# A change to a kernel

A Trainium2 kernel in raw Bass. Each change is traced through the code before it is run; then its result is given, and at the end why.

## The inputs

From the reference program:

~~~python
D_MODEL = 1024
BATCH = 1
SEQ = 512
DEPTH = 2
DEC_BATCH = 8
DEC_SEQ = 16
PAST_LEN = 256
CHUNK = 64
Q_BLOCK = 128
EPS = 1e-6
FOX_HEADS = 6
FOX_DIM = 64
FOX_W = FOX_HEADS * FOX_DIM
DSA_HEADS = 4
DSA_DIM = 64
DSA_W = DSA_HEADS * DSA_DIM
IDX_HEADS = 8
IDX_DIM = 32
TOPK_MAX = 256
MLA_HEADS = 6
MLA_Q_LORA = 256
MLA_KV_LORA = 128
MLA_NOPE = 64
MLA_ROPE = 32
MLA_V = 64
MLA_W = MLA_HEADS * MLA_V
ROPE_THETA = 10000.0
REL_BUCKETS = 32
REL_MAX_DIST = 128
D_FF = -(-8 * D_MODEL // (3 * 256)) * 256
IN_SPLITS = (FOX_W, FOX_W, FOX_W, FOX_HEADS,
             DSA_W, DSA_DIM, DSA_DIM, IDX_HEADS * IDX_DIM, IDX_DIM, IDX_HEADS,
             MLA_Q_LORA, MLA_KV_LORA, MLA_ROPE)
D_IN = sum(IN_SPLITS)
kernel_name = 'hybrid_streaming_encoder_step'
~~~

The reference program's inputs, by name, type and shape:

~~~text
x_prompt: float32 [1, 512, 1024]
x_sample: float32 [8, 16, 1024]
cache_fox_k: float32 [2, 8, 256, 6, 64]
cache_fox_v: float32 [2, 8, 256, 6, 64]
cache_fox_logf: float32 [2, 8, 256, 6]
cache_dsa_k: float32 [2, 8, 256, 64]
cache_dsa_v: float32 [2, 8, 256, 64]
cache_idx_k: float32 [2, 8, 256, 32]
cache_mla_ckv: float32 [2, 8, 256, 128]
cache_mla_kpe: float32 [2, 8, 256, 32]
rel_bias: float32 [32, 4]
norm_mix: float32 [2, 1024]
w_in: float32 [2, 1024, 2254]
fox_gq: float32 [2, 64]
fox_gk: float32 [2, 64]
fox_bf: float32 [2, 6]
dsa_gq: float32 [2, 64]
dsa_gk: float32 [2, 64]
idx_gk: float32 [2, 32]
mla_gqa: float32 [2, 256]
mla_wqb: float32 [2, 256, 576]
mla_gqn: float32 [2, 64]
mla_gqr: float32 [2, 32]
mla_gkv: float32 [2, 128]
mla_gkr: float32 [2, 32]
mla_wkvb: float32 [2, 128, 768]
mla_gkn: float32 [2, 64]
w_fox_out: float32 [2, 384, 1024]
w_dsa_out: float32 [2, 256, 1024]
w_mla_out: float32 [2, 384, 1024]
w_gate: float32 [2, 1024, 3072]
w_o: float32 [2, 1024, 1024]
norm_ffn: float32 [2, 1024]
w_ffn_in: float32 [2, 1024, 5632]
w_ffn_out: float32 [2, 2816, 1024]
~~~

## The kernel

This version passes the check below. Parts that the changes do not touch are left out, as marked.

~~~python
from contextlib import ExitStack
import concourse.bass as bass
from concourse import mybir
F32 = mybir.dt.float32
F32R = mybir.dt.float32r
BF16 = mybir.dt.bfloat16
ALU = mybir.AluOpType
ACT = mybir.ActivationFunctionType
AX = mybir.AxisListType
P = 128
D, DEPTH, SEQ, DECB, DECT, PAST = 1024, 2, 512, 8, 16, 256
FH, DH, MH, IH = 6, 4, 6, 8
HD, IDM, ROPE = 64, 32, 32
QL, KVL = 256, 128
DFF = 2816
TT = (SEQ + DECB * DECT) // P
PT_TILES = SEQ // P
NTOK = TT * P
HALF = NTOK // 2
KD = D // P
MD = HD + ROPE
EPS = 1e-6
K_PROMPT = min(256, SEQ // 4)
K_SAMPLE = min(256, (PAST + DECT) // 4)
PAD = -K_SAMPLE % 8
NEG, FILL, PICKED, PICK_AT, HUGE = -1e30, -3.0e38, -3.3e38, -3.2e38, 3.0e38
IDX_SCALE = float(IDM) ** -0.5 * float(IH) ** -0.5
GROUPS = [(1158, 384), (1542, 296), (0, 384), (384, 384), (768, 390), (1838, 416)]
FF_GROUPS = [8, 8, 6]
C_IN = 0
C_GATE = C_IN + 4 * len(GROUPS)
C_O = C_GATE + 4 * KD
C_FF = C_O + 8
CHUNKS = C_FF + sum(3 * k for k in FF_GROUPS)
CONST = {}
# ... lines 36 to 40 left out
NCONST = _at
MASK = {}
# ... lines 43 to 46 left out
NMASK = _at
GAIN = {}
# ... lines 49 to 53 left out
NGAIN = _at
FOX_ITEMS = [("fox", h, t) for h in range(FH) for t in range(PT_TILES)] + [("foxs", None, b) for b in range(DECB)]
MLA_ITEMS = [("mla", h, t) for h in range(MH) for t in range(PT_TILES)] + [("mlas", None, b) for b in range(DECB)]
DSA_ITEMS = [("dsa", h, t) for t in range(PT_TILES) for h in range(DH)] + [("dsas", None, b) for b in range(DECB)]
I_FOX, I_MLA, I_DSA = 0, len(FOX_ITEMS), len(FOX_ITEMS) + len(MLA_ITEMS)
ALL_ITEMS = FOX_ITEMS + MLA_ITEMS + DSA_ITEMS
N_ITEMS = len(ALL_ITEMS)
I_FOXS, I_MLAS, I_DSAS = I_MLA - DECB, I_DSA - DECB, N_ITEMS - DECB
IX_JOBS = [(t, h) for t in range(PT_TILES - 1, 0, -1) for h in range(IH)]
PICKS = [("s", r, r == (K_SAMPLE + PAD) // 8 - 1) for r in range((K_SAMPLE + PAD) // 8)] \
    + [(t, r, r == K_PROMPT // 8 - 1) for t in range(PT_TILES - 1, 0, -1) for r in range(K_PROMPT // 8)]
SIDE = [[] for _ in range(N_ITEMS + 4)]
# ... lines 66 to 85 left out
_ORDER = ("index_sum", "mlas_values", "mla_turn", "mlas_turn", "mla_norm", "mlas_norm", "mla_expand", "mlas_keys", "mla_latent",
# ... lines 87 to 89 left out
_JOBS_OF = {"mlas_values": 2, "mla_turn": 4, "mlas_turn": 2, "mla_expand": 4, "mlas_keys": 2, "mla_latent": 1,
            "mlas_latent": 1, "foxs": 3, "dsas_turn": 1, "index": 1}
JOB, JOBS = {}, 0
DSA_ORDER = [TT - 1] + list(range(PT_TILES))
# ... lines 94 to 99 left out
ROOT, ROOT_WIDTHS = {}, []
# ... lines 101 to 106 left out
RSLOT = 4
class Signal:
    def __init__(self, sem, per_layer=0, credit=0):
        self.sem, self.per_layer, self.credit = sem, per_layer, credit
    def at(self, layer, n):
        return layer * self.per_layer + (self.credit + n)
def build_program(nc, io):
    ctx = ExitStack()
    with ctx:
        def sig(name, per_layer=0, credit=0):
            return Signal(ctx.enter_context(nc.semaphore(name)), per_layer, credit)
        top = [704]
        def take(nbytes):
            at = top[0]
            top[0] += (nbytes + 31) // 32 * 32
            return at
        def place(name, shape, off, dt=F32):
            return nc.alloc_sbuf_tensor_at(name, shape, dt, offset=off)
# ... lines 125 to 180 left out
        x_sb = place("x_sb", [P, TT, D], r_x)
# ... lines 182 to 283 left out
        def cst(name, a=0, b=None, rows=P):
            at, w = CONST[name]
            return consts[0:rows, at + a:at + (w if b is None else b)]
        def msk(name, a=0, b=None, rows=P):
            at, w = MASK[name]
            return masks[0:rows, at + a:at + (w if b is None else b)]
        def gn(name):
            at, w = GAIN[name]
            return gains[:, at:at + w]
        ps = ctx.enter_context(nc.psum_tensor("ps", [P, 8, 512], F32))
        ident = cst("ident")
        STORED = 16 * TT
        chunk_landed = [sig(f"chunk_landed{k}", 16 * CHUNKS // 2) for k in range(2)]
        hi_made, lo_made, w_used = sig("hi_made", CHUNKS), sig("lo_made", CHUNKS, 2), sig("w_used", CHUNKS, 2)
# ... lines 298 to 306 left out
        tile_done, proj_out = sig("tile_done", row_groups * (TT - 1)), sig("proj_out", len(GROUPS) * TT)
        x_added = sig("x_added", (2 + 2 * len(FF_GROUPS)) * TT, TT)
# ... lines 309 to 330 left out
        def rows_bcast(ap, n):
            return bass.AP(tensor=ap.tensor, offset=ap.offset, ap=[list(ap.ap[0]), [0, n]] + [list(x) for x in ap.ap[1:]])
        def cols_bcast(ap, n):
            return bass.AP(tensor=ap.tensor, offset=ap.offset, ap=[list(x) for x in ap.ap] + [[0, n]])
        def stepped(ap, step, n):
            return bass.AP(tensor=ap.tensor, offset=ap.offset, ap=[list(ap.ap[0]), [step, n], list(ap.ap[-1])])
        def item_shape(i):
            kind, h, t = ALL_ITEMS[i]
            rows = {"foxs": 96, "mlas": 96, "dsas": DH * DECT}.get(kind, P)
            blocks = t + 1 if rows == P else PAST // P + 1
            return kind, h, t, rows, blocks, blocks * P
        def output_parts(i):
            kind, h, t, rows, _, _ = item_shape(i)
            bank = 4 + i % 2
            if rows == P:
                r = slice(HD * (h % 2), HD * (h % 2) + HD)
                return [(r, h // 2, slice(t * P, (t + 1) * P), ps[r, bank, 0:P])]
            pairs = rows // 32
            cols = slice(SEQ + DECT * t, SEQ + DECT * t + DECT)
            return [(slice(HD * e, HD * e + HD), slice(0, pairs), cols,
                     stepped(ps[HD * e:HD * e + HD, bank, DECT * e:DECT * e + DECT], 2 * DECT, pairs)) for e in range(2)]
        SCALE = {"fox": HD ** -0.5, "mla": MD ** -0.5, "dsa": HD ** -0.5}
# ... lines 353 to 356 left out
        def out_rows(name, layer, t):
            if t < PT_TILES:
                a = io["p_" + name]
                return a[layer, 0, t * P:(t + 1) * P]
            a = io["s_" + name]
            return a.rearrange("l b s h d -> l (b s) h d")[layer] if len(a.shape) == 5 else a.rearrange("l b s d -> l (b s) d")[layer]
        def norm_bank(q, j):
            return 2 + j % 3 if q else 6 + j % 2
        block = ctx.enter_context(nc.Block())
        def own_wait(eng, tick):
            eng.sem_inc(tick.sem, 1)
        @block.sync
        def _(sp):
            sp.dma_start(onehot[:, :], io["onehot"]).then_inc(tab_in.sem, 16)
            sp.dma_start(relb[:, :, :], io["rel_bias"]).then_inc(tab_in.sem, 16)
            for t in range(TT):
                sp.dma_start(x_sb[:, t, :], x_rows[t]).then_inc(x0_in.sem, 16)
            sp.dma_start(gnorm[:, :], io["norms"][0].partition_broadcast(P)).then_inc(gnorm_in.sem, 16)
            sp.dma_start(consts[:, :], io["consts"]).then_inc(const_in.sem, 16)
            for L in range(DEPTH):
                def chunk(c, slot, width=1024, layer=L):
                    sp.wait_ge(lo_made.sem, lo_made.at(layer, c - 1))
                    own_wait(sp, sp_tick)
                    sp.dma_start(raw[slot][:, 0:width], io["weights"][layer, c, :, 0:width]).then_inc(chunk_landed[slot].sem, 16)
                def store_x():
                    for t in range(TT):
                        sp.dma_start(y_rows[t], x_sb[:, t, :]).then_inc(y_out.sem, 16)
                if L == 0:
                    chunk(0, 0, 2 * GROUPS[0][1])
# ... lines 386 to 393 left out
                def past(name, b):
                    return io["cache_" + name][L, b].rearrange("(j p) n -> p j n", p=P)
                def all_past(name):
                    return io["cache_" + name][L].rearrange("b (j p) n -> p b j n", p=P)
# ... lines 398 to 482 left out
                for t in range(TT):
                    sp.dma_start(x_sb[:, t, :], y_rows[t]).then_inc(x_in.sem, 16)
                with sp.Fori(0, (C_O - C_GATE) // 2) as i:
                    for k in range(2):
# ... lines 487 to 497 left out
                if L + 1 < DEPTH:
                    chunk(0, 0, 2 * GROUPS[0][1], L + 1)
                    chunk(1, 1, 2 * GROUPS[0][1], L + 1)
                sp.wait_ge(x_added.sem, x_added.at(L, 8 * TT))
                own_wait(sp, sp_tick)
                store_x()
# ... lines 504 to 508 left out
        def _(pe):
            pe.sem_inc(w_used.sem, w_used.credit)
            pe.wait_ge(tab_in.sem, 32)
            for h in range(DH):
                for half in range(2):
                    mm = pe.matmul(ps[:, 2 * h + half, 0:HALF], relb[:, h, :], onehot[:, half * HALF:(half + 1) * HALF], start=True, stop=True)
            mm.then_inc(tab_done.sem, 1)
            pe.wait_ge(const_in.sem, 16)
            w_of = lambda slot: ((w_hi[slot], 0), (w_hi[slot], 1), (w_lo[slot], 0))
            for L in range(DEPTH):
                def norm_transposes(q, t):
                    pe.wait_ge(ln_xn.sem, ln_xn.at(L, TT * q + t + 1))
                    for half in range(2):
                        j = 2 * t + half
                        if j >= 3 - (q == 0):
                            pe.wait_ge(ln_lo.sem, ln_lo.at(L, 2 * TT * q + j - 1 - q))
                        for k in range(4):
                            last = pe.transpose(ps[:, norm_bank(q, j), k * P:(k + 1) * P],
                                                xn[:, t % 2, (4 * half + k) * P:(4 * half + k + 1) * P], ident)
                        last.then_inc(ln_tr.sem, 1)
                def row_chunk(c, slot, width, x_pair, k0, first, last, bank0, bank_free):
                    pe.wait_ge(lo_made.sem, lo_made.at(L, c + 1))
                    for t in range(TT):
                        if first:
                            bank_free(t)
                        for kk in range(2):
                            for n, (w, x) in enumerate(w_of(slot)):
                                mm = pe.matmul(ps[:, (bank0 + t) % 8, 0:width], x_pair[x][:, k0 + kk, t * P:(t + 1) * P],
                                               w[:, kk * width:(kk + 1) * width],
                                               start=first and kk == 0 and n == 0, stop=last and kk == 1 and n == 2)
                        if last and t < TT - 1:
                            mm.then_inc(tile_done.sem, 1)
                    mm.then_inc(w_used.sem, 1)
                h_pair, mix_pair, act_pair = (h_hi, h_lo), (mix_hi, mix_lo), (act_hi, act_lo)
                def column_tile(pair, slot, w0, nk, x_pair):
                    for kk in range(nk):
                        for n, (w, x) in enumerate(w_of(slot)):
                            for half in range(2):
                                mm = pe.matmul(ps[:, 2 * pair + half, 0:HALF],
                                               w[:, (w0 + kk) * P:(w0 + kk + 1) * P],
                                               x_pair[x][:, kk, half * HALF:(half + 1) * HALF],
                                               start=kk == 0 and n == 0, stop=kk == nk - 1 and n == 2)
                    return mm
                norm_transposes(0, 0)
                norm_transposes(0, 1)
                def proj_bank_free(n):
                    if n < TT:
                        if n + 2 < TT:
                            norm_transposes(0, n + 2)
                        pe.wait_ge(ln_lo.sem, ln_lo.at(L, 2 * n + 2))
                    if n >= 8:
                        pe.wait_ge(proj_out.sem, proj_out.at(L, n - 7))
# ... lines 561 to 564 left out
                def bank_of(j):
                    if j >= 2:
                        pe.wait_ge(tp_out.sem, tp_out.at(L, j - 1))
                    return 6 + j % 2
                def moved(j):
                    pe.wait_ge(tp_out.sem, tp_out.at(L, j))
                    own_wait(pe, pe_tick)
                def transposes(j, blocks):
                    bank = bank_of(j)
                    own_wait(pe, pe_tick)
                    for n, src in enumerate(blocks):
                        rows, cols = src.shape[0], src.shape[-1]
                        last = pe.transpose(ps[0:cols, bank, n * P:n * P + rows], src, cst("ident", 0, rows, rows))
                    last.then_inc(tp_done.sem, 1)
                def block(a, n):
                    return bass.AP(tensor=a.tensor, offset=a.offset + n * P, ap=[list(a.ap[0]), [1, P]])
                def scores(i):
# ... lines 582 to 621 left out
                    else:
# ... lines 623 to 629 left out
                        mm = pe.matmul(out, msk("rsel", HD * t, HD * (t + 1)), pen_streams[:, :], start=False, stop=True)
                    mm.then_inc(it_scores.sem, 1)
                def turn(i):
                    _, _, _, rows, blocks, _ = item_shape(i)
                    pe.wait_ge(it_norm.sem, it_norm.at(L, i + 1))
                    if i:
                        pe.wait_ge(it_pt.sem, it_pt.at(L, i))
                    if rows < 96:
                        own_wait(pe, pe_tick)
                    for j in range(blocks):
                        last = pe.transpose(ps[:, 3, j * P:j * P + rows], probs[0:rows, i % 3, j * P:(j + 1) * P],
                                            cst("ident", 0, rows, rows))
                    last.then_inc(it_tr.sem, 1)
                def values(i):
# ... lines 644 to 664 left out
                    if kind in ("foxs", "mlas"):
                        for pair in range(FH // 2):
                            for j in range(blocks):
# ... lines 668 to 671 left out
                                mm = pe.matmul(ps[:, bank, 32 * pair:32 * pair + 32], v, pt[:, j * P + 32 * pair:j * P + 32 * pair + 32],
                                               start=j == 0, stop=j == blocks - 1)
                    mm.then_inc(it_pv.sem, 1)
                def beside(kind, n):
                    if (kind, n) not in JOB:
# ... lines 677 to 696 left out
                    if kind == "mla_expand":
                        moved(JOB["mla_latent", n] + 1)
                        for half in range(2):
                            bank = bank_of(j + half)
                            for k in range(2):
                                mm = pe.matmul(ps[:, bank, 0:288], ct[:, s, k, :], wqb[:, k, 288 * half:288 * half + 288],
                                               start=k == 0, stop=k == 1)
                            mm.then_inc(tp_done.sem, 1)
                        for half in range(2):
                            bank = bank_of(j + 2 + half)
# ... lines 707 to 739 left out
                pe.wait_ge(masks_made.sem, 1)
                pe.wait_ge(proj_out.sem, proj_out.at(L, TT * (len(GROUPS) - 1)))
                pe.wait_ge(dsa_ready.sem, dsa_ready.at(L, TT))
                for t in DSA_ORDER:
# ... lines 744 to 771 left out
                for s in range(DECB + 2):
# ... lines 773 to 777 left out
                    if 1 <= s <= DECB:
# ... lines 779 to 782 left out
                        else:
                            pe.wait_ge(proj_out.sem, proj_out.at(L, TT * len(GROUPS)))
                        pe.matmul(ps[:, b % 2, 0:PAST], zi[:, b % 2, :], iktb[:, b % 2, :], start=True, stop=False)
                        pe.matmul(ps[:, b % 2, PAST:PAST + P], zi[:, b % 2, :], xt[:, 3, SEQ:NTOK], start=False, stop=True).then_inc(ix_done.sem, 1)
                    if s >= 2:
                        b = s - 2
# ... lines 789 to 811 left out
                with pe.Fori(0, KD // 2) as i:
                    for r in range(2):
                        n, p0 = 2 * i + r, 2 * r
                        c = C_GATE + 4 * n
                        G, Y = (p0 % 4, (p0 + 1) % 4, (p0 + 1) % 4), ((p0 + 2) % 4, (p0 + 3) % 4, p0 % 4)
                        for k in range(2):
                            pe.wait_ge(lo_made.sem, lo_made.at(L, c + k + 1))
                            pe.wait_ge(y_used.sem, y_used.at(L, 3 * n + k - 2))
                            column_tile(G[k], k, 0, KD, h_pair).then_inc(w_used.sem, 1)
                        pe.wait_ge(lo_made.sem, lo_made.at(L, c + 3))
                        pe.wait_ge(y_used.sem, y_used.at(L, 3 * n))
                        column_tile(Y[0], 0, 0, 3, at_fox).then_inc(y_done.sem, 1)
                        pe.wait_ge(gate_ready.sem, gate_ready.at(L, 3 * n))
                        column_tile(Y[1], 0, 3, 2, at_dsa).then_inc(y_done.sem, 1)
                        pe.wait_ge(gate_ready.sem, gate_ready.at(L, 3 * n + 1))
                        column_tile(Y[2], 0, 5, 3, at_mla).then_inc(w_used.sem, 1)
                        pe.wait_ge(lo_made.sem, lo_made.at(L, c + 4))
                        pe.wait_ge(gate_ready.sem, gate_ready.at(L, 3 * n + 2))
                        column_tile(G[2], 1, 0, KD, h_pair).then_inc(w_used.sem, 1)
                def mix_bank_free(n):
                    if n in (0, 2, 4):
                        pe.wait_ge(y_used.sem, y_used.at(L, 3 * KD - 2 + n // 2))
                    if n == 6:
                        pe.wait_ge(gate_ready.sem, gate_ready.at(L, 3 * KD))
                    if n >= 8:
                        pe.wait_ge(x_added.sem, x_added.at(L, n - 7))
                for og in range(2):
                    for k in range(4):
                        if og == 0:
                            pe.wait_ge(mix_ready.sem, mix_ready.at(L, 2 * k + 2))
                        row_chunk(C_O + 4 * og + k, k % 2, 512, mix_pair, 2 * k, k == 0, k == 3, TT * og,
                                  lambda t: mix_bank_free(TT * og + t))
                for t in range(TT):
                    norm_transposes(1, t)
                pe.wait_ge(ln_lo.sem, ln_lo.at(L, 4 * TT))
                c0, j0 = C_FF, 0
                for q, nk in enumerate(FF_GROUPS):
                    added = 2 * TT * (q + 1)
                    own_wait(pe, pe_tick)
                    with pe.Fori(0, nk // 2) as i:
                        for r in range(2):
                            c, jg = c0 + 4 * i + 2 * r, j0 + 2 * i + r
                            for u, used in ((0, silu_ready), (1, act_ready)):
                                pe.wait_ge(lo_made.sem, lo_made.at(L, c + u + 1))
                                pe.wait_ge(used.sem, used.at(L, jg - 1))
                                if q:
                                    pe.wait_ge(x_added.sem, x_added.at(L, added - 6 + 2 * (2 * r + u)))
                                column_tile((q + 2 * r + u) % 4, u, 0, KD, h_pair).then_inc(w_used.sem, 1)
                    c0, j0 = c0 + 2 * nk, j0 + nk
                    def act_bank_free(n):
                        if n == 0:
                            pe.wait_ge(act_ready.sem, act_ready.at(L, j0 - 1))
                        if n == 4:
                            pe.wait_ge(silu_ready.sem, silu_ready.at(L, j0))
                        if n >= 8:
                            pe.wait_ge(x_added.sem, x_added.at(L, added + n - 7))
                    for og in range(2):
                        for k in range(nk // 2):
# ... lines 870 to 876 left out
        def _(act):
            def copy(dst, src, scale=1.0):
                return act.activation(dst, src, ACT.Copy, scale=scale)
# ... lines 880 to 882 left out
            for L in range(DEPTH):
                def hi(c, slot, width=1024):
                    act.wait_ge(chunk_landed[slot].sem, chunk_landed[slot].at(L, 16 * landed_count(c, slot)))
                    act.wait_ge(w_used.sem, w_used.at(L, c - 1))
                    copy(w_hi[slot][:, 0:width], raw[slot][:, 0:width]).then_inc(hi_made.sem, 1)
                def landed_count(c, slot):
                    return (c - slot) // 2 + 1 if isinstance(c, int) else c_half[0]
                c_half = [None]
                def hi_loop(half, c, slot):
                    c_half[0] = half + 1
                    hi(c, slot)
                def norm_hi(q):
                    def mean_square(t):
                        if q or L:
                            act.wait_ge(x_added.sem, x_added.at(L, TT + t + 1 if q else t + 1 - TT))
                        if t:
                            act.wait_ge(ln_sum.sem, ln_sum.at(L, TT * q + t))
                        act.activation(x_squares[:, :], x_sb[:, t, :], ACT.Square, scale=D ** -0.5,
                                       accum_out=lnss[:, t:t + 1]).then_inc(ln_sum.sem, 1)
                    for t in range(3):
                        mean_square(t)
                    for j in range(2 * TT):
                        act.wait_ge(ln_tr.sem, ln_tr.at(L, 2 * TT * q + j + 1))
                        t, half = j // 2, j % 2
                        copy(h_hi[:, 4 * half:4 * half + 4, t * P:(t + 1) * P],
                             ps[:, norm_bank(q, j), :].rearrange("p (k n) -> p k n", k=4)).then_inc(ln_hi.sem, 1)
                        if half and t + 3 < TT:
                            mean_square(t + 3)
                        if q == 0 and j == 3:
                            hi(1, 1, 2 * GROUPS[0][1])
                hi(0, 0, 2 * GROUPS[0][1])
                norm_hi(0)
                if L == 0:
                    act.wait_ge(masks_in.sem, 16)
                    copy(masks[:, :], masks_f32[:, :]).then_inc(masks_made.sem, 1)
                act.wait_ge(y_out.sem, y_out.at(L, 0))
                proj = [lambda t: p_d[:, t, :], lambda t: p_i[:, t, :], lambda t: p_qk[:, t, 0:384],
                        lambda t: p_qk[:, t, 384:768], lambda t: p_v[:, t, :], lambda t: p_m[:, t, :]]
                for g, (_, width) in enumerate(GROUPS):
                    for k in range(4):
                        c = 4 * g + k + 1
                        if c > 1:
# ... lines 925 to 930 left out
                    for t in range(TT):
                        if t < TT - 1:
                            act.wait_ge(tile_done.sem, tile_done.at(L, 4 * g + t + 1))
                        else:
                            act.wait_ge(w_used.sem, w_used.at(L, 4 * g + 4))
                        copy(proj[g](t), ps[:, (TT * g + t) % 8, 0:width]).then_inc(proj_out.sem, 1)
                def move(j, make):
                    act.wait_ge(tp_done.sem, tp_done.at(L, j + 1))
                    make(ps[:, 6 + j % 2, :]).then_inc(tp_out.sem, 1)
                def heads_out(dst, n, kd, t, h0, scale=1.0):
                    return lambda b: copy(dst[0:kd, h0:h0 + n, t * P:t * P + P], b[0:kd, 0:n * P].rearrange("p (h c) -> p h c", h=n), scale)
                def as_blocks(b, n, rows=P):
                    return b[0:rows, 0:n * P].rearrange("p (k c) -> p k c", k=n)
                def exp(i):
                    kind, h, t, rows, blocks, width = item_shape(i)
                    s = i % 3
                    act.wait_ge(it_max.sem, it_max.at(L, i + 1))
                    if i >= 3:
                        act.wait_ge(it_tr.sem, it_tr.at(L, i - 2))
                    src = probs if kind[0:3] == "dsa" else ps
                    act.activation(probs[0:rows, s, 0:width], src[0:rows, s, 0:width], ACT.Exp, bias=mx[0:rows, s, 1:2],
                                   accum_out=mx[0:rows, s, 2:3]).then_inc(it_exp.sem, 1)
                def turned_out(i):
                    _, _, _, rows, blocks, _ = item_shape(i)
                    act.wait_ge(it_tr.sem, it_tr.at(L, i + 1))
                    if i >= 2:
                        act.wait_ge(it_pv.sem, it_pv.at(L, i - 1))
                    view = lambda a: a.rearrange("p (j r) -> p j r", r=P)[:, :, 0:rows]
                    copy(view(probs_t[:, i % 2, 0:blocks * P]), view(ps[:, 3, 0:blocks * P])).then_inc(it_pt.sem, 1)
                def normalise(i):
                    _, _, _, rows, blocks, width = item_shape(i)
                    act.wait_ge(it_sum.sem, it_sum.at(L, i + 1))
                    p = probs[0:rows, i % 3, 0:width]
                    copy(p, p, mx[0:rows, i % 3, 3:4]).then_inc(it_norm.sem, 1)
                def outputs_hi(i):
                    kind = item_shape(i)[0][0:3]
                    if i == 0:
                        act.wait_ge(store_fox.sem, store_fox.at(L, 3 * STORED))
                    if i == I_MLA:
                        act.wait_ge(store_mla.sem, store_mla.at(L, 2 * STORED))
                    act.wait_ge(it_pv.sem, it_pv.at(L, i + 1))
                    a_hi = {"fox": at_fox, "mla": at_mla, "dsa": at_dsa}[kind][0]
                    for r, pairs, cols, src in output_parts(i):
                        last = copy(a_hi[r, pairs, cols], src)
                    last.then_inc(it_hi.sem, 1)
                def beside(kind, n):
# ... lines 977 to 992 left out
                    if kind == "mla_expand":
                        act.wait_ge(sq_sum.sem, sq_sum.at(L, ROOT[kind, n]))
                        if n == 0:
                            act.wait_ge(ix_used.sem, ix_used.at(L, len(IX_JOBS)))
                            act.wait_ge(store_fox.sem, store_fox.at(L, 3 * STORED))
                        for half in range(2):
                            def q_parts(b):
                                copy(qa[:, s, 3 * half:3 * half + 3, :], b[:, 0:288].rearrange("p (h c) -> p h c", h=3))
                                return act.activation(sq_a[:, 288 * half:288 * half + 288], b[:, 0:288], ACT.Square)
                            move(j + half, q_parts)
                        def k_parts(b):
                            copy(ka[:, s, :, 0:HD], b[:, 0:384].rearrange("p (h c) -> p h c", h=MH))
                            return act.activation(sq_b[:, :], b[:, 0:384], ACT.Square)
# ... lines 1006 to 1017 left out
                        def new_keys(b):
                            copy(kn_mla[:, :, :], as_blocks(b, 3))
                            return copy(rope_new[:, :], b[0:ROPE, 384:512])
# ... lines 1021 to 1026 left out
                            def k_parts(b):
                                copy(k_mlas[:, s, m, :], b[:, 0:384])
                                return act.activation((sq_a, sq_b)[m][:, 0:384], b[:, 0:384], ACT.Square)
# ... lines 1030 to 1034 left out
                            def keys(b):
                                copy(ktbm[:, s, :, m * P:(m + 1) * P], as_blocks(b, 3))
                                return copy(rope_past[:, s, m * P:(m + 1) * P], b[0:ROPE, 384:512])
# ... lines 1038 to 1048 left out
                def gate_sums(b):
                    copy(fk_aug[:, :, :, HD], b[:, 0:PT_TILES * FH].rearrange("p (t h) -> p t h", t=PT_TILES), -1.0)
                    return copy(gate_new[:, :], b[0:FH, P:2 * P], -1.0)
                move(JOB["gate_sums", 0], gate_sums)
                move(JOB["weights", 0], lambda b: copy(w8[:, :], b[:, 0:DECB]))
                def fox_moves(t):
                    j = JOB["fox", t]
                    if t < PT_TILES:
                        move(j, heads_out(qt, 4, HD, t, 0, gcol[0:HD, 0:1]))
                        move(j + 1, heads_out(qt, 2, HD, t, 4, gcol[0:HD, 0:1]))
                        move(j + 2, heads_out(kt, 4, HD + 1, t, 0))
                        move(j + 3, heads_out(kt, 2, HD + 1, t, 4))
                    else:
                        move(j, lambda b: copy(qn_fox[:, :, :], as_blocks(b, 3), gcol[:, 0:1]))
                        move(j + 1, lambda b: copy(kn_fox[:, :, :], as_blocks(b, 3)))
# ... lines 1064 to 1087 left out
                act.wait_ge(it_out.sem, it_out.at(L, N_ITEMS))
                with act.Fori(0, KD // 2) as i:
                    for r in range(2):
                        n, c, half = 2 * i + r, C_GATE + 8 * i + 4 * r, C_GATE // 2 + 4 * i + 2 * r
                        for k in range(4):
                            hi_loop(half + (k + 1) // 2, c + k + 1, (k + 1) % 2)
                            if k != 2:
                                g = {0: 0, 1: 1, 3: 2}[k]
                                act.wait_ge(w_used.sem, w_used.at(L, c + k + 1))
                                act.wait_ge(y_used.sem, y_used.at(L, 3 * n + g - 2))
                                pair = {0: 2 * r, 1: 2 * r + 1, 3: 2 * r + 1}[k]
                                act.activation(halves(sg[:, g, :]), two(pair), ACT.Sigmoid).then_inc(gate_ready.sem, 1)
                with act.Fori(0, 2) as og:
                    for k in range(4):
                        hi_loop(C_O // 2 + 2 * og + (k + 1) // 2, C_O + 4 * og + k + 1, (k + 1) % 2)
                norm_hi(1)
                c0, j0 = C_FF, 0
                for q, nk in enumerate(FF_GROUPS):
                    with act.Fori(0, nk // 2) as i:
                        for r in range(2):
                            c, jg, half = c0 + 4 * i + 2 * r, j0 + 2 * i + r, c0 // 2 + 2 * i + r
                            hi_loop(half, c + 1, 1)
                            act.wait_ge(w_used.sem, w_used.at(L, c + 1))
                            act.wait_ge(act_ready.sem, act_ready.at(L, jg - 1))
                            act.activation(halves(sg[:, r, :]), two((q + 2 * r) % 4), ACT.Silu).then_inc(silu_ready.sem, 1)
                            hi_loop(half + 1, c + 2, 0)
                    c0, j0 = c0 + 2 * nk, j0 + nk
# ... lines 1115 to 1123 left out
        def _(pool):
# ... lines 1125 to 1128 left out
            for L in range(DEPTH):
                if L:
                    pool.wait_ge(w_used.sem, w_used.at(L, 0))
                pool.memset(wz[:, :, :], 0.0)
                pool.drain()
# ... lines 1134 to 1139 left out
                def norm_roots(q):
                    for t in range(TT):
                        pool.wait_ge(ln_sum.sem, ln_sum.at(L, TT * q + t + 1))
                        pool.tensor_tensor(lnss[:, t:t + 1], lnss[:, t:t + 1], eps[:, 0:1], ALU.add)
                        pool.drain()
                        pool.tensor_tensor(lnr[:, t:t + 1], lnss[:, t:t + 1], mhalf[:, 0:1], ALU.pow).then_inc(ln_root.sem, 1)
                norm_roots(0)
                for n, width in enumerate(ROOT_WIDTHS):
                    if n == 2 * TT:
                        pool.wait_ge(w_used.sem, w_used.at(L, C_GATE))
                        pool.wait_ge(h_saved.sem, h_saved.at(L, 32 * KD))
                        own_wait(pool, pool_tick)
# ... lines 1152 to 1163 left out
        def _(dve):
# ... lines 1165 to 1168 left out
                last = dve.tensor_copy(bvec[:, h, :].rearrange("p (a b) -> p a b", a=2), ps[:, 2 * h:2 * h + 2, 0:HALF])
            last.then_inc(tab_out.sem, 1)
            dve.wait_ge(x0_in.sem, 16 * TT)
            dve.wait_ge(const_made.sem, 1)
            for L in range(DEPTH):
                def step(ins):
                    dve.drain()
                    return ins
                def lo(c, slot, width=1024):
                    dve.wait_ge(hi_made.sem, hi_made.at(L, c + 1))
                    dve.tensor_tensor(w_lo[slot][:, 0:width], raw[slot][:, 0:width],
                                                   w_hi[slot][:, 0:width].bitcast(F32), ALU.subtract).then_inc(lo_made.sem, 1)
                def norm(q):
                    def rest(t):
                        for half in range(2):
                            j = 2 * t + half
                            dve.wait_ge(ln_hi.sem, ln_hi.at(L, 2 * TT * q + j + 1))
                            dst = slice(4 * half, 4 * half + 4), slice(t * P, (t + 1) * P)
                            dve.tensor_tensor(h_lo[:, dst[0], dst[1]], ps[:, norm_bank(q, j), :].rearrange("p (k n) -> p k n", k=4),
                                                         h_hi[:, dst[0], dst[1]].bitcast(F32), ALU.subtract).then_inc(ln_lo.sem, 1)
                    dve.wait_ge(gnorm_in.sem, gnorm_in.at(L, 16 * (q + 1)))
                    for t in range(TT):
                        dve.wait_ge(ln_root.sem, ln_root.at(L, TT * q + t + 1))
                        if t >= 2:
                            dve.wait_ge(ln_tr.sem, ln_tr.at(L, 2 * TT * q + 2 * t - 2))
                        dve.scalar_tensor_tensor(xn[:, t % 2, :], x_sb[:, t, :], lnr[:, t:t + 1], gnorm[:, :], ALU.mult, ALU.mult).then_inc(ln_xn.sem, 1)
                        if t:
                            rest(t - 1)
                    rest(TT - 1)
                lo(0, 0, 2 * GROUPS[0][1])
                norm(0)
                def mul(dst, a, b):
                    return dve.tensor_tensor(dst, a, b, ALU.mult)
                def roots_of(part, spans):
                    for a, b, k in spans:
                        v = ssq[:, ROOT[part] % RSLOT, a:b]
                        last = dve.tensor_scalar(v, v, k, EPS, ALU.mult, ALU.add)
                    last.then_inc(sq_sum.sem, 1)
                def sums_of(part, a, src, d):
                    n = src.shape[-1] // d
                    return dve.tensor_reduce(ssq[:, ROOT[part] % RSLOT, a:a + n], src.rearrange("p (h d) -> p h d", d=d), AX.X, ALU.add)
                def root_of(part, a, b):
                    return rsq[:, ROOT[part] % RSLOT, a:b]
                def rooted(part):
                    dve.wait_ge(sq_root.sem, sq_root.at(L, ROOT[part] + 1))
                def rope(dst, src, n, t):
                    a, b = ropet[:, 0, 0:n, :], ropet[:, 1, 0:n, :]
                    half = ROPE // 2
                    mul(a, src, rows_bcast(cst("cos", ROPE * t, ROPE * t + ROPE), n))
                    mul(b[:, :, 0:half], src[:, :, half:ROPE], rows_bcast(cst("sin", ROPE * t, ROPE * t + half), n))
                    step(mul(b[:, :, half:ROPE], src[:, :, 0:half], rows_bcast(cst("sin", ROPE * t + half, ROPE * t + ROPE), n)))
                    return dve.tensor_tensor(dst, a, b, ALU.add)
                def dsa_sums(t):
                    if t == 0:
                        dve.wait_ge(proj_out.sem, proj_out.at(L, 2 * TT))
                    mul(sq_a[:, 0:320], p_d[:, t, 0:320], p_d[:, t, 0:320])
                    step(mul(sq_a[:, 320:352], p_i[:, t, 256:288], p_i[:, t, 256:288]))
                    sums_of(("dsa", t), 0, sq_a[:, 0:320], HD)
                    step(sums_of(("dsa", t), 5, sq_a[:, 320:352], IDM))
                    roots_of(("dsa", t), [(0, 5, 1.0 / HD), (5, 6, 1.0 / IDM)])
                def dsa_norm(t):
                    rooted(("dsa", t))
                    q = p_d[:, t, 0:256].rearrange("p (h d) -> p h d", d=HD)
                    mul(q, q, cols_bcast(root_of(("dsa", t), 0, 4), HD))
                    k, ik, iw = p_d[:, t, 256:320], p_i[:, t, 256:288], p_i[:, t, 288:296]
                    dve.scalar_tensor_tensor(k, k, root_of(("dsa", t), 4, 5), gn("dgk"), ALU.mult, ALU.mult)
                    dve.tensor_scalar(iw, iw, IDX_SCALE, None, ALU.mult)
                    step(dve.scalar_tensor_tensor(ik, ik, root_of(("dsa", t), 5, 6), gn("igk"), ALU.mult, ALU.mult))
                    dve.tensor_copy(bkrep[:, t, :, :], rows_bcast(k, 2))
                    step(dve.tensor_copy(ikrep[:, t, :, :], rows_bcast(ik, 4))).then_inc(dsa_ready.sem, 1)
                def fox_sums(t):
                    if t == 0:
                        dve.wait_ge(proj_out.sem, proj_out.at(L, 4 * TT))
                    mul(sq_a[:, 0:384], p_qk[:, t, 0:384], p_qk[:, t, 0:384])
                    step(mul(sq_b[:, :], p_qk[:, t, 384:768], p_qk[:, t, 384:768]))
                    sums_of(("fox", t), 0, sq_a[:, 0:384], HD)
                    step(sums_of(("fox", t), FH, sq_b[:, :], HD))
                    roots_of(("fox", t), [(0, 12, 1.0 / HD)])
                def fox_norm(t):
                    rooted(("fox", t))
                    qk = p_qk[:, t, :].rearrange("p (h d) -> p h d", d=HD)
                    step(mul(qk, qk, cols_bcast(root_of(("fox", t), 0, 2 * FH), HD)))
                LATENT = ((0, QL, "gqa"), (QL, QL + KVL, "gkv"), (QL + KVL, QL + KVL + ROPE, "gkr"))
                def latent_sums(t):
                    if t == 0:
                        dve.wait_ge(proj_out.sem, proj_out.at(L, 6 * TT))
                    for n, (a, b, g) in enumerate(LATENT):
                        last = dve.tensor_tensor_reduce(sq_a[:, a:b], p_m[:, t, a:b], p_m[:, t, a:b], 1.0 / (b - a), EPS,
                                                        ALU.mult, ALU.add, ssq[:, ROOT["latent", t] % RSLOT, n:n + 1])
                    step(last.then_inc(sq_sum.sem, 1))
                def latent_norm(t):
                    rooted(("latent", t))
                    for n, (a, b, g) in enumerate(LATENT):
                        last = dve.scalar_tensor_tensor(p_m[:, t, a:b], p_m[:, t, a:b], root_of(("latent", t), n, n + 1), gn(g), ALU.mult, ALU.mult)
                    step(last)
                    rope(kpe[:, t:t + 1, :], p_m[:, t:t + 1, QL + KVL:QL + KVL + ROPE], 1, t).then_inc(latent_ready.sem, 1)
                    dve.drain()
# ... lines 1266 to 1285 left out
                dve.scalar_tensor_tensor(logf[:, :, :], z, 0.0, lf_t[:, 3], ALU.min, ALU.subtract).then_inc(lf_log.sem, 1)
                dve.wait_ge(w_used.sem, w_used.at(L, C_GATE))
                dve.wait_ge(h_saved.sem, h_saved.at(L, 32 * KD))
                for t in range(TT):
# ... lines 1290 to 1318 left out
                dve.tensor_copy(sdec[:, PAD:PAD + PAST], ps[:, 5, 0:PAST])
                step(dve.tensor_tensor(sdec[:, PAD + PAST:PAD + PAST + P], ps[:, 5, PAST:PAST + P], cst("fdec"), ALU.add)).then_inc(sdec_made.sem, 1)
                def maxima(i):
                    kind, h, t, rows, blocks, width = item_shape(i)
# ... lines 1323 to 1333 left out
                    if kind == "dsa" and t:
                        step(dve.tensor_tensor_reduce(src, src, pen[:, t - 1, 0:width], 1.0, -HUGE, ALU.add, ALU.max, mx[0:rows, s, 0:1]))
                        dve.tensor_scalar(mx[0:rows, s, 1:2], mx[0:rows, s, 0:1], -1.0, None, ALU.mult).then_inc(it_max.sem, 1)
                    else:
                        dve.tensor_reduce(mx[0:rows, s, 1:2], src, AX.X, ALU.max, negate=True).then_inc(it_max.sem, 1)
                def reciprocal(i):
                    rows = item_shape(i)[3]
                    dve.wait_ge(it_exp.sem, it_exp.at(L, i + 1))
                    dve.reciprocal(mx[0:rows, i % 3, 3:4], mx[0:rows, i % 3, 2:3]).then_inc(it_sum.sem, 1)
                def outputs(i):
                    kind, h, t, rows, blocks, _ = item_shape(i)
                    dve.wait_ge(it_hi.sem, it_hi.at(L, i + 1))
                    a_hi, a_lo = {"fox": at_fox, "mla": at_mla, "dsa": at_dsa}[kind[0:3]]
                    for r, pairs, cols, src in output_parts(i):
                        last = dve.tensor_tensor(a_lo[r, pairs, cols], src, a_hi[r, pairs, cols].bitcast(F32), ALU.subtract)
                    last.then_inc(it_out.sem, 1)
                def own_queries(dst, src, b):
                    for e in range(2):
                        r = slice(HD * e, HD * e + HD)
                        pairs = src.shape[1]
                        last = dve.tensor_copy(stepped(dst[r, DECT * e:DECT * e + DECT], 96 + 2 * DECT if pairs == 3 else 2 * DECT, pairs),
                                               src[r, :, SEQ + DECT * b - (NTOK - src.shape[2]):SEQ + DECT * b - (NTOK - src.shape[2]) + DECT])
                    return last
                def beside(kind, n):
                    s = n % 2
                    if kind == "index_sum":
                        t, h = IX_JOBS[n]
                        w = (t + 1) * P
                        acc, scale = pen[:, t - 1, 0:w], p_i[:, t, 288 + h:289 + h]
                        dve.wait_ge(tp_out.sem, tp_out.at(L, JOB["index", n] + 1))
                        if h == 0:
                            last = dve.tensor_scalar(acc, relu[:, s, 0:w], scale, None, ALU.mult)
# ... lines 1366 to 1443 left out
                with dve.Fori(0, KD // 2) as i:
                    for r in range(2):
# ... lines 1446 to 1455 left out
                        dve.tensor_tensor(acc, acc, term, ALU.add)
                        lo(c + 4, 0)
                        dve.drain()
                        dve.wait_ge(gate_ready.sem, gate_ready.at(L, 3 * n + 3))
                        dve.wait_ge(w_used.sem, w_used.at(L, c + 3))
                        mul(halves(term), halves(sg[:, 2, :]), two(2 * r % 4)).then_inc(y_used.sem, 1)
                        dve.wait_ge(y_used.sem, y_used.at(L, 3 * n + 3))
                        dve.tensor_tensor(acc, acc, term, ALU.add)
                        dve.drain()
                        dve.tensor_copy(mix_hi[:, n, :], acc)
                        dve.drain()
                        dve.tensor_tensor(mix_lo[:, n, :], acc, mix_hi[:, n, :].bitcast(F32), ALU.subtract).then_inc(mix_ready.sem, 1)
                def add_rows(og, index, c, bank0):
                    for t in range(TT):
                        if t < TT - 1:
                            dve.wait_ge(tile_done.sem, tile_done.at(L, index + t + 1))
                        else:
                            dve.wait_ge(w_used.sem, w_used.at(L, c + 1))
                        x = x_sb[:, t, bass.ds(og * 512, 512)]
                        dve.tensor_tensor(x, x, ps[:, (bank0 + t) % 8, :], ALU.add).then_inc(x_added.sem, 1)
                dve.wait_ge(x_in.sem, x_in.at(L, 16 * TT))
                own_wait(dve, dve_tick)
                for og in range(2):
                    for k in range(4):
                        lo(C_O + 4 * og + k + 1, (k + 1) % 2)
                    add_rows(og, 4 * len(GROUPS) + 4 * og, C_O + 4 * og + 3, TT * og)
                norm(1)
                c0, j0, d0 = C_FF, 0, 4 * len(GROUPS) + 8
                for q, nk in enumerate(FF_GROUPS):
                    with dve.Fori(0, nk // 2) as i:
                        for r in range(2):
                            c, j = c0 + 4 * i + 2 * r, 2 * i + r
                            lo(c + 1, 1)
                            lo(c + 2, 0)
                            dve.wait_ge(silu_ready.sem, silu_ready.at(L, j0 + j + 1))
                            dve.wait_ge(w_used.sem, w_used.at(L, c + 2))
                            mul(halves(ff_act[:, :]), halves(sg[:, r, :]), two((q + 2 * r + 1) % 4))
                            dve.drain()
                            dve.tensor_copy(act_hi[:, j, :], ff_act[:, :])
# ... lines 1495 to 1503 left out
                    c0, d0 = c0 + nk, d0 + 8
                dve.wait_ge(x_added.sem, x_added.at(L, 8 * TT))
def shape_constants():
    import numpy as np
# ... lines 1508 to 1512 left out
    pos = np.concatenate([np.arange(SEQ), PAST + np.tile(np.arange(DECT), DECB)]).reshape(TT, P)
# ... lines 1514 to 1539 left out
    def rows(c0, mat, widths):
        k = mat.shape[1] // (2 * P)
        for a, width in widths:
            for n in range(k):
                part = mat[:, 2 * P * n:2 * P * (n + 1), a:a + width].reshape(DEPTH, 2, P, width)
                w[:, c0, :, 0:2 * width] = part.transpose(0, 2, 1, 3).reshape(DEPTH, P, 2 * width)
                c0 += 1
    def column(c, mat, n):
        w[:, c] = mat[:, :, P * n:P * (n + 1)].reshape(DEPTH, KD, P, P).transpose(0, 2, 1, 3).reshape(DEPTH, P, 1024)
# ... lines 1549 to 1567 left out
OUTPUTS = [("y_prompt", (1, SEQ, D)), ("y_sample", (DECB, DECT, D))] + [
# ... lines 1569 to 1572 left out
def kernel(**inputs):
# ... lines 1574 to 1593 left out
    io = {n: nc.dram_tensor(f"in_{n}", a.shape, F32, kind="ExternalInput").ap() for n, a in arrays.items()}
    for n, shape in OUTPUTS:
        io[n] = nc.dram_tensor(f"out_{n}", shape, F32, kind="ExternalOutput").ap()
    io["bias_rows"] = nc.dram_tensor("bias_rows", (DH, P, NTOK), F32, kind="Internal").ap()
    io["h_parts"] = nc.dram_tensor("h_parts", (2, P, KD, NTOK), F32, kind="Internal").ap()
# ... lines 1599 to 1602 left out
~~~

## The check

Each version is built for the chip and then run in the instruction-level simulator with its race detector on. The run must end, and the outputs must be finite and agree with the reference within bounds. A version can fail by a data race, a semaphore race, a deadlock, NaN or inf, wrong values, a read of memory that it has not written, or a refusal by the build. The simulator fills memory that was never written with NaN and refuses most reads of bytes that still belong to an earlier tile.

## Change 1, to the kernel above

~~~diff
--- before.py
+++ after.py
@@ -539,6 +539,21 @@
                         if last and t < TT - 1:
                             mm.then_inc(tile_done.sem, 1)
                     mm.then_inc(w_used.sem, 1)
+                def row_chunk_pair(c, width, x_pair, k0, bank0, between):
+                    for slot in range(2):
+                        pe.wait_ge(lo_made.sem, lo_made.at(L, c + slot + 1))
+                    for t in range(TT):
+                        between(t)
+                        for slot in range(2):
+                            for kk in range(2):
+                                for n, (w, x) in enumerate(w_of(slot)):
+                                    mm = pe.matmul(ps[:, (bank0 + t) % 8, 0:width], x_pair[x][:, k0 + 2 * slot + kk, t * P:(t + 1) * P],
+                                                   w[:, kk * width:(kk + 1) * width],
+                                                   start=False, stop=slot == 1 and kk == 1 and n == 2)
+                            if t == TT - 1:
+                                mm.then_inc(w_used.sem, 1)
+                        if t < TT - 1:
+                            mm.then_inc(tile_done.sem, 1)
                 h_pair, mix_pair, act_pair = (h_hi, h_lo), (mix_hi, mix_lo), (act_hi, act_lo)
                 def column_tile(pair, slot, w0, nk, x_pair):
                     for kk in range(nk):
@@ -836,12 +851,16 @@
                     if n >= 8:
                         pe.wait_ge(x_added.sem, x_added.at(L, n - 7))
                 for og in range(2):
-                    for k in range(4):
+                    for k in range(4 - 2 * og):
                         if og == 0:
                             pe.wait_ge(mix_ready.sem, mix_ready.at(L, 2 * k + 2))
                         row_chunk(C_O + 4 * og + k, k % 2, 512, mix_pair, 2 * k, k == 0, k == 3, TT * og,
                                   lambda t: mix_bank_free(TT * og + t))
-                for t in range(TT):
+                def norm_between(t):
+                    if t >= 3:
+                        norm_transposes(1, t - 3)
+                row_chunk_pair(C_O + 6, 512, mix_pair, 4, TT, norm_between)
+                for t in range(2, TT):
                     norm_transposes(1, t)
                 pe.wait_ge(ln_lo.sem, ln_lo.at(L, 4 * TT))
                 c0, j0 = C_FF, 0
@@ -908,8 +927,11 @@
                              ps[:, norm_bank(q, j), :].rearrange("p (k n) -> p k n", k=4)).then_inc(ln_hi.sem, 1)
                         if half and t + 3 < TT:
                             mean_square(t + 3)
-                        if q == 0 and j == 3:
-                            hi(1, 1, 2 * GROUPS[0][1])
+                        if j == 3:
+                            if q == 0:
+                                hi(1, 1, 2 * GROUPS[0][1])
+                            else:
+                                hi(C_FF, 0)
                 hi(0, 0, 2 * GROUPS[0][1])
                 norm_hi(0)
                 if L == 0:
@@ -1097,9 +1119,8 @@
                                 act.wait_ge(y_used.sem, y_used.at(L, 3 * n + g - 2))
                                 pair = {0: 2 * r, 1: 2 * r + 1, 3: 2 * r + 1}[k]
                                 act.activation(halves(sg[:, g, :]), two(pair), ACT.Sigmoid).then_inc(gate_ready.sem, 1)
-                with act.Fori(0, 2) as og:
-                    for k in range(4):
-                        hi_loop(C_O // 2 + 2 * og + (k + 1) // 2, C_O + 4 * og + k + 1, (k + 1) % 2)
+                for c in range(C_O + 1, C_FF):
+                    hi(c, c % 2)
                 norm_hi(1)
                 c0, j0 = C_FF, 0
                 for q, nk in enumerate(FF_GROUPS):
@@ -1178,7 +1199,7 @@
                     dve.wait_ge(hi_made.sem, hi_made.at(L, c + 1))
                     dve.tensor_tensor(w_lo[slot][:, 0:width], raw[slot][:, 0:width],
                                                    w_hi[slot][:, 0:width].bitcast(F32), ALU.subtract).then_inc(lo_made.sem, 1)
-                def norm(q):
+                def norm(q, added=None):
                     def rest(t):
                         for half in range(2):
                             j = 2 * t + half
@@ -1187,11 +1208,18 @@
                             dve.tensor_tensor(h_lo[:, dst[0], dst[1]], ps[:, norm_bank(q, j), :].rearrange("p (k n) -> p k n", k=4),
                                                          h_hi[:, dst[0], dst[1]].bitcast(F32), ALU.subtract).then_inc(ln_lo.sem, 1)
                     dve.wait_ge(gnorm_in.sem, gnorm_in.at(L, 16 * (q + 1)))
+                    if q:
+                        for t in range(3):
+                            added(t)
                     for t in range(TT):
                         dve.wait_ge(ln_root.sem, ln_root.at(L, TT * q + t + 1))
                         if t >= 2:
                             dve.wait_ge(ln_tr.sem, ln_tr.at(L, 2 * TT * q + 2 * t - 2))
                         dve.scalar_tensor_tensor(xn[:, t % 2, :], x_sb[:, t, :], lnr[:, t:t + 1], gnorm[:, :], ALU.mult, ALU.mult).then_inc(ln_xn.sem, 1)
+                        if q and t + 3 < TT:
+                            added(t + 3)
+                        if q and t == 3:
+                            lo(C_FF, 0)
                         if t:
                             rest(t - 1)
                     rest(TT - 1)
@@ -1465,21 +1493,24 @@
                         dve.tensor_copy(mix_hi[:, n, :], acc)
                         dve.drain()
                         dve.tensor_tensor(mix_lo[:, n, :], acc, mix_hi[:, n, :].bitcast(F32), ALU.subtract).then_inc(mix_ready.sem, 1)
+                def add_row(og, index, c, bank0, t):
+                    if t < TT - 1:
+                        dve.wait_ge(tile_done.sem, tile_done.at(L, index + t + 1))
+                    else:
+                        dve.wait_ge(w_used.sem, w_used.at(L, c + 1))
+                    x = x_sb[:, t, bass.ds(og * 512, 512)]
+                    dve.tensor_tensor(x, x, ps[:, (bank0 + t) % 8, :], ALU.add).then_inc(x_added.sem, 1)
                 def add_rows(og, index, c, bank0):
                     for t in range(TT):
-                        if t < TT - 1:
-                            dve.wait_ge(tile_done.sem, tile_done.at(L, index + t + 1))
-                        else:
-                            dve.wait_ge(w_used.sem, w_used.at(L, c + 1))
-                        x = x_sb[:, t, bass.ds(og * 512, 512)]
-                        dve.tensor_tensor(x, x, ps[:, (bank0 + t) % 8, :], ALU.add).then_inc(x_added.sem, 1)
+                        add_row(og, index, c, bank0, t)
                 dve.wait_ge(x_in.sem, x_in.at(L, 16 * TT))
                 own_wait(dve, dve_tick)
-                for og in range(2):
-                    for k in range(4):
-                        lo(C_O + 4 * og + k + 1, (k + 1) % 2)
-                    add_rows(og, 4 * len(GROUPS) + 4 * og, C_O + 4 * og + 3, TT * og)
-                norm(1)
+                for k in range(4):
+                    lo(C_O + k + 1, (k + 1) % 2)
+                add_rows(0, 4 * len(GROUPS), C_O + 3, 0)
+                for c in range(C_O + 5, C_FF):
+                    lo(c, c % 2)
+                norm(1, lambda t: add_row(1, 4 * len(GROUPS) + 4, C_O + 7, TT, t))
                 c0, j0, d0 = C_FF, 0, 4 * len(GROUPS) + 8
                 for q, nk in enumerate(FF_GROUPS):
                     with dve.Fori(0, nk // 2) as i:
~~~

### Trace

1. The diff, hunk by hunk.
- PE, `row_chunk_pair`: two chunks per token tile, `start=False`, banks `(bank0 + t) % 8`. `between(t)` runs before tile t's matmuls. `w_used` is incremented twice at t = TT-1, and `tile_done` at t < TT-1.
- PE, output projection: og = 1 runs only k = 0, 1 through `row_chunk`. The pair then takes chunks C_O+6 and C_O+7, with `norm_transposes(1, t - 3)` inside at t = 3, 4. The following loop covers t = 2..4.
- ACT, `norm_hi`: for q = 1, `hi(C_FF, 0)` runs at j = 3.
- ACT: the `Fori` over og becomes static `hi(c, c % 2)` for C_O+1..C_FF-1.
- DVE, `norm`: takes `added`, calls it for t = 0..2 up front and for t+3 inside the loop, and runs `lo(C_FF, 0)` at t = 3.
- DVE: `add_row` is split out. The og = 1 adds move into `norm(1, ...)`, and lo runs for C_O+5..C_FF-1.

2. Constants. TT = (512 + 128)/128 = 5. C_GATE = 24, C_O = 24 + 32 = 56, C_FF = 64, CHUNKS = 64 + 66 = 130. `w_used` has credit 2, given by PE at its start, so `w_used.at(L, n)` means that n chunks of the layer are used.

3. Are the pair's matmul indices right? c = 62 and k0 = 4, so `k0 + 2 * slot + kk` gives 4, 5 for chunk 62 and 6, 7 for chunk 63. The replaced calls had k0 = 2k with k = 2, 3, which is the same. Banks (5 + t) % 8 are 5, 6, 7, 0, 1, as for chunks 60 and 61. Chunk 60 has `first` true, so each bank's group is opened there; the pair continues with `start=False` and stops at slot 1, kk 1, n 2. The norm transposes go to banks 2, 3, 4, outside those five, so they clear no written bits there. This closes.

4. Do weight counts still match? ACT runs hi for 57..63, with slots 1, 0, 1, 0, 1, 0, 1. `landed_count(63, 1)` = 32, and `landed_count(64, 0)` = 33; the old loop gave 28 + 2 + 2 + 1 = 33 for chunk 64. `hi(63, 1)` waits for `w_used.at(L, 62)`, met once chunk 61 is used. DVE runs lo 57..60, the five og = 0 adds, then lo 61, 62, 63. The pair's waits are `lo_made.at(L, 63)` and `at(L, 64)`, both produced before DVE enters `norm(1)`. The pair can start.

5. `tile_done` for og = 1: the index is 28, so `add_row` at t = 0..3 waits for 29..32. Chunks 60 and 61 have `last` false and give none. The pair gives one after each of t = 0..3. The counts match.
For t = 4, `add_row` waits for `w_used.at(L, c + 1)` with c = 63, that is 64. Chunk 63 gives that only after the pair's last matmul at t = 4.

6. First trips. PE runs the pair's t = 0, 1, 2 with no norm work. DVE runs `added(0)`, `added(1)`, `added(2)`, raising `x_added` to n = 6, 7, 8. ACT's `mean_square(0)` waits for `x_added.at(L, 6)` and proceeds. Pool's root for t = 0 follows. DVE at loop t = 0 waits for `ln_root`, writes `xn[:, 0]` and increments `ln_xn` to 6. The `gnorm_in` wait precedes all this; the SP lines that feed it are left out.

7. PE at pair t = 3. `norm_between(3)` calls `norm_transposes(1, 0)`, which waits for `ln_xn.at(L, 6)`, met in step 6. For j = 0, 1 the test `j >= 3 - (q == 0)` is j >= 3, false. The transposes go to banks 2 and 3. Those banks held og = 0 tiles 2 and 3, and DVE read them in `add_rows(0, ...)` before writing xn. Then tile 3's matmuls run and `tile_done` reaches 32.
DVE meanwhile is in `added(3)`, which waits for 32. It called this after the xn write, so there is no cycle here. At t = 0 it makes no `rest` call.

8. PE at pair t = 4. `norm_between(4)` calls `norm_transposes(1, 1)`, which waits for `ln_xn.at(L, 7)`. DVE at loop t = 1 gives this after root 1, since `added(1)` was early. Half 0 has j = 2, no `ln_lo` wait, bank 4. Half 1 has j = 3, and 3 >= 3 holds, so PE executes `pe.wait_ge(ln_lo.sem, ln_lo.at(L, 2 * TT * q + j - 1 - q))`, which is 10 + 3 - 1 - 1 = 11. Bank 2 + 3 % 3 = 2 is being reused, so this waits for the subtract of j = 0.

9. Who raises `ln_lo` to 11? Norm 0 gives ten; the eleventh is half 0 of `rest(0)` in `norm(1)`. DVE's text at loop t = 1 is the xn write, then `if q and t + 3 < TT: added(t + 3)`, then `if t: rest(t - 1)`. With t = 1, t + 3 = 4 < 5, so `added(4)` comes before `rest(0)`. By step 5 it waits for `w_used.at(L, 64)`.
PE gives that only after tile 4's matmuls, which follow `between(4)` in its stream. So PE waits for `rest(0)` while DVE waits for PE's tile 4.

10. Could an initial credit or another engine break the cycle? The `ln_lo` declaration is left out. Its uses fix the meaning: `ln_lo.at(L, 2 * n + 2)` is required for tile n of the projection, and `at(L, 4 * TT)` for all 20. The only printed increments are in `rest`. The 64th chunk of `w_used` comes only from the pair. ACT's copies for j = 0, 1, 2 can finish, then ACT waits at j = 3 for `ln_tr`, which PE cannot issue. Its `mean_square(4)` and `hi(C_FF, 0)` come later. Pool waits for the fifth sum. Nobody supplies either count.
The Trainium skill has each engine running its own instruction stream, synchronised only through semaphores (Trainium Architecture — The Big Picture), so a blocked wait is not overtaken by later work such as `rest(0)`.

11. Remaining places. `lo(C_FF, 0)` at t = 3 needs `hi(C_FF, 0)`, which ACT issues after j = 3. PE's transposes for j = 3 come before tile 4, so this adds no second cycle by itself. The h and xn writes now overlap the pair's reads of `mix_hi` and `mix_lo`; the placements of these buffers are left out, so no overlap of bytes can be claimed. `x_sb` adds and squares touch different tiles or are ordered by `x_added`.

12. Weighing. The one established fault is the cycle of steps 8 and 9. It depends on no timing and is met in layer 0. An aliasing race is only conceivable in unseen placements. The forecast is that the run stops with PE at `ln_lo` 11 and DVE at `w_used` 64.

Verdict before the run: it deadlocks (chance of passing: 3 in 100).

### Result

The version deadlocked.

~~~text
DeadlockException: Deadlock detected!
simulate(): machine quiescent with 42 timeline(s) still parked — deadlock:
  core 0 I-13334: parked on SemWait { wait: SyncWait { sync_type: semaphore, id: 123, ant_name: Some("ln_tr"), wait_mode: sem_ge_imm, wait_value: Some(14), wait_reg: None }, receive_overhead_ns: 8 }
  core 0 I-15778: parked on SemWait { wait: SyncWait { sync_type: semaphore, id: 120, ant_name: Some("ln_sum"), wait_mode: sem_ge_imm, wait_value: Some(10), wait_reg: None }, receive_overhead_ns: 35 }
  core 0 I-17656: parked on SemWait { wait: SyncWait { sync_type: semaphore, id: 104, ant_name: Some("w_used"), wait_mode: sem_ge_imm, wait_value: Some(66), wait_reg: None }, receive_overhead_ns: 7 }
  core 0 I-4807: parked on SemWait { wait: SyncWait { sync_type: semaphore, id: 125, ant_name: Some("ln_lo"), wait_mode: sem_ge_imm, wait_value: Some(11), wait_reg: None }, receive_overhead_ns: 29 }
[cut]
~~~

## Trying a fix

Steps 8 and 9 found this cycle: I-4807 waits for `ln_lo` 11, and I-17656 for `w_used` 66, which is 64 plus credit 2. `ln_tr` 14 and `ln_sum` 10 follow from it. `rest(0)` must precede `added(4)`; moving it keeps the PE interleaving. The message is cut.

~~~diff
--- before.py
+++ after.py
@@ -1217,10 +1217,10 @@
                             dve.wait_ge(ln_tr.sem, ln_tr.at(L, 2 * TT * q + 2 * t - 2))
                         dve.scalar_tensor_tensor(xn[:, t % 2, :], x_sb[:, t, :], lnr[:, t:t + 1], gnorm[:, :], ALU.mult, ALU.mult).then_inc(ln_xn.sem, 1)
-                        if q and t + 3 < TT:
-                            added(t + 3)
                         if q and t == 3:
                             lo(C_FF, 0)
                         if t:
                             rest(t - 1)
+                        if q and t + 3 < TT:
+                            added(t + 3)
                     rest(TT - 1)
                 lo(0, 0, 2 * GROUPS[0][1])
~~~

At t = 1, `rest(0)` needs only the transposes of pair tile 3 and their ACT copies. It raises `ln_lo` to 12, so PE finishes tile 4 and `added(4)` runs. `added(3)` still precedes root 3, and `lo(C_FF, 0)` needs nothing from `rest(2)`. Semaphore totals are unchanged. The remaining risk is an unseen overlap of `xn`, `x_squares` or the h buffers with data that the pair reads, which the deadlock may have hidden. Chance of passing: 85 in 100.

The patched version passed the check.

The run confirms that `rest(0)` before `added(4)` breaks the cycle; the patched version was not run on a chip. The patch cures the fault. It gives up issuing the add of tile 4 ahead of `rest(0)` at t = 1; the add of tile 3 keeps its place, since the trip at t = 0 makes no `rest` call. By the printed code, moving `norm_transposes(1, 1)` behind the pair on PE would mend it too, with less interleaving (not run). The check passed the hunks together and proves none alone.

## Why change 1 failed

The rule comes from code and skill page together: each engine has its own instruction stream, synchronised only by semaphores, and a blocked wait holds what follows it, here the subtract that frees a reused bank. A chip would hang on the same counts (not run). The passing kernel was protected because all og = 1 matmuls and adds preceded `norm(1)`.

The trace in hindsight. The forecast was right, and steps 8 and 9 decided it. The two engines that step 10 names as held up, ACT and Pool, are parked as it said. The declaration of `ln_lo` is left out, and step 10 inferred no credit from its uses; the printed wait value settles that. Step 11 left the placement of the `mix` and `h` buffers open; the deadlock says nothing on it, but the patched version, with the same overlap, passed the race detector. Its view that `lo(C_FF, 0)` adds no cycle agrees with the code and with the run, since the patch leaves that call at t = 3.

To carry over. When one engine's work is interleaved into another stage's loop, list for each tile what each engine must finish before its next blocking wait, including the wait that frees a reused PSUM bank, and check that the increment that wait needs does not stand behind a wait on the interleaved stage's own end.
